# A change to a kernel

A Trainium2 kernel in raw Bass. Each change is traced through the code before it is run; then its result is given, and at the end why.

## The inputs

From the reference program:

~~~python
D_MODEL = 1024
BATCH = 1
SEQ = 512
DEPTH = 1
GRID_W = 64
CTX_LEN = 256
MIX_W = D_MODEL
NA_HEADS = 8
NA_HEAD_DIM = 64
NA_W = NA_HEADS * NA_HEAD_DIM
NA_KH = 8
NA_KW = 16
SGU_GROUPS = 8
SGU_W = MIX_W - NA_W
SGU_GROUP_DIM = SGU_W // SGU_GROUPS
SGU_CHUNK = 128
IN_COLS = 3 * NA_W + 2 * SGU_W
N_GROUPS = 4
EXPERTS_PER_GROUP = 4
N_EXPERTS = N_GROUPS * EXPERTS_PER_GROUP
TOP_K = 2
D_EXPERT = D_MODEL // 2
N_MOD = 6
EPS = 1e-6
DEPTH_2 = 2
D_MIX = D_MODEL
D_CONV = D_MIX // 4
D_LRU = D_MIX // 4
D_ATTN = D_MIX // 2
CONV_KERNEL = 31
LRU_HEADS = 4
LRU_HEAD_DIM = D_LRU // LRU_HEADS
LRU_CONV = 4
LRU_C = 8.0
HEAD_DIM = 64
N_Q_HEADS = D_ATTN // HEAD_DIM
N_KV_HEADS = 2
GQA_REP = N_Q_HEADS // N_KV_HEADS
KV_DIM = N_KV_HEADS * HEAD_DIM
WINDOW = 128
BLOCK = 128
REL_BUCKETS = 32
REL_MAX_DIST = 128
D_FF = 2816
ALPHA = (2.0 * DEPTH_2) ** 0.25
BETA = (8.0 * DEPTH_2) ** -0.25
LN_EPS = 1e-5
D_IN = 2 * D_CONV + 2 * D_LRU + D_ATTN + 2 * KV_DIM
def setup_inputs(seed=0):
    out = dict(first_inputs(seed))
    for name, value in second_inputs(seed + 1).items():
        if name != "x":
            out[name + "_2"] = value
    return out
def setup_inputs(seed=0):
    import zlib
    import numpy as np
    out = dict(_drawn_inputs(seed))
    spreads = {}
    factors = {'q_gain': 8.0,
     'k_gain': 8.0,
     'rpb': 8.0,
     'sgu_ln': 200.0,
     'sgu_b': 200.0,
     'out_gain': 16.587,
     'rg_b': 200.0,
     're_b': 200.0,
     'conv_dw_b_2': 8.0,
     'conv_ln_g_2': 3.138,
     'conv_ln_b_2': 8.0,
     'lru_conv_b_2': 3.857,
     'lru_ba_2': 64.0,
     'lru_bx_2': 31.638,
     'attn_sinks_2': 23.436,
     'rg_w': 2.889,
     're_w': 3.533,
     'w1': 2.746,
     'rel_bias_2': 2.782}
    for name, (base, spread) in spreads.items():
        noise = np.random.default_rng([zlib.crc32(name.encode()), seed]).standard_normal(out[name].shape)
        drawn = base * np.exp(spread * noise) if base else spread * noise
        out[name] = __import__('jax').numpy.asarray(drawn.astype(out[name].dtype))
    for name, factor in factors.items():
        out[name] = (out[name] * factor).astype(out[name].dtype)
    return out
~~~

## The kernel

This version passes the check below. Parts that the changes do not touch are left out, as marked.

~~~python
import concourse.bass as bass
from concourse import mybir
from contextlib import ExitStack
import numpy as np
import math
f32 = mybir.dt.float32
f32r = mybir.dt.float32r
ALU = mybir.AluOpType
ACT = mybir.ActivationFunctionType
AX = mybir.AxisListType
ds = bass.ds
P = 128
SEQ = 512
D = 1024
KC = D // P
TB = SEQ // P
HALF = 512
# ... lines 18 to 34 left out
NEG = -1e30
# ... lines 36 to 53 left out
GROUPS, EPG, EXPERTS = 4, 4, 16
D_EXP = 512
MAX_BLOCKS = 23
N_WIN = 4 * 7
AW = 512
AN = D // AW
N_FIRST = N_WIN + 8
class Tile:
    def __init__(self, at, pairs=0):
        self.at, self.pairs, self.slot = at, pairs, at % 2
# ... lines 64 to 69 left out
        self.nc, self.A, self.PS = nc, A, PS
        self.rows = nc.dram_tensor("dist_rows", [QH, P, DIST], f32, kind="Internal").ap()
        self.bucket_hot, self.relb = room[0:32, 0, 0:DIST], room[0:32, 0, DIST:DIST + QH]
        self.mask, self.by_dist = room[:, 0, HALF:HALF + DIST], room[:, 1, 0:DIST]
        self.wide = room[0:32, 1, HALF:HALF + P]
        self.loaded, self.widened, self.product, self.ready, self.stored = [sem("dist_" + n) for n in ("loaded", "widened", "product", "ready", "stored")]
# ... lines 76 to 95 left out
def shared(nc, ctx):
    S = Shared()
    sb = lambda n, shape, dt=f32: ctx.enter_context(nc.sbuf_tensor(n, shape, dt))
    sem = lambda n: ctx.enter_context(nc.semaphore(n))
    S.xtok = sb("xtok", [P, TB, D])
    S.xT_hi = sb("xT_hi", [P, KC, SEQ], f32r)
    S.xT_lo = sb("xT_lo", [P, KC, SEQ], f32r)
    S.raw = sb("w_raw", [P, 2, D])
    S.whi = sb("w_part_hi", [P, 2, D], f32r)
    S.wlo = sb("w_part_lo", [P, 2, D], f32r)
    S.ident = sb("identity", [P, P])
    S.PS = ctx.enter_context(nc.psum_tensor("PS", [P, 8, 512], f32))
    S.w_loaded = [sem("w_loaded0"), sem("w_loaded1")]
    S.w_hi, S.w_lo, S.w_used = sem("w_hi_ready"), sem("w_lo_ready"), sem("w_used")
    return S
def first_block(nc, ctx0, S, A, stop=None):
    xtok, xT_hi, xT_lo, raw, whi, wlo, ident, PS = S.xtok, S.xT_hi, S.xT_lo, S.raw, S.whi, S.wlo, S.ident, S.PS
# ... lines 113 to 115 left out
    def sem(n):
        own_sems.append(nc.alloc_semaphore(n))
        return own_sems[-1]
    def sb(c, n, shape, dt=f32):
        return c.enter_context(nc.sbuf_tensor(n, shape, dt))
# ... lines 121 to 137 left out
    XT = (xT_hi, xT_lo)
# ... lines 139 to 141 left out
    ssum = sb(ctx, "sum_of_squares", [P, 8])
    tmp = sb(ctx, "evac_tmp1", [P, 2, SEQ])
# ... lines 144 to 146 left out
    v_rows = nc.dram_tensor("v_rows", [SEQ, HALF], f32, kind="Internal").ap()
    ys = nc.dram_tensor("expert_rows", [MAX_BLOCKS * P, D], f32, kind="Internal").ap()
    xs_rows = nc.dram_tensor("slot_rows", [(MAX_BLOCKS + 1) * P, D], f32, kind="Internal").ap()
# ... lines 150 to 164 left out
    late_rows = nc.dram_tensor("late_rows", [3, D], f32, kind="Internal").ap()
# ... lines 166 to 184 left out
        def _(pool):
            nc.gpsimd.memset(rpad[:, :], 0.0)
            nc.gpsimd.memset(eps6[:, :], EPS)
            pool.drain().then_inc(s_rps, 1)
# ... lines 189 to 286 left out
    HC = (hc_hi, hc_lo)
    def chunk(i):
        kc, of_ctx = i % KC, i // KC
        src = PS[:, 4 + kc // 2, kc % 2 * CTX:(kc % 2 + 1) * CTX] if of_ctx else PS[:, kc, :]
# ... lines 291 to 293 left out
        src, b, s, (hi, _), full = chunk(i)
# ... lines 295 to 299 left out
        nc.scalar.activation(hi, src, ACT.Identity, bias=b, scale=s).then_inc(hi1, 1)
    def modulate_dve(dve, i):
        src, b, s, (hi, lo), full = chunk(i)
# ... lines 303 to 316 left out
        def _(sp):
            w_in_tile = lambda n: load_tile(sp, Tile(n), A["w_in"][0, n % 4 * 2 * P:(n % 4 + 1) * 2 * P, cols[n // 4] * HALF:(cols[n // 4] + 1) * HALF].rearrange("(k p) n -> p k n", p=P))
            w_in_tile(0)
            w_in_tile(1)
            sp.dma_start(xn[:, TB:, :], A["ctx"][0].rearrange("(b p) d -> p b d", p=P)).then_inc(s_ctx, 16)
            sp.dma_start(ln_row[:, :], A["sgu_ln"][0].partition_broadcast(P)).then_inc(s_row, 16)
            sp.dma_start(qk_gain[:, :], A["qk_gainT"]).then_inc(s_row, 16)
            for n in range(2, N_WIN):
                w_in_tile(n)
# ... lines 326 to 500 left out
    with nc.Block() as block:
        @block.sync
        def _(sp):
            sp.dma_start(wsT[:, :, :], A["sgu_wT"]).then_inc(s_w, 16)
            sp.dma_start(bsT[:, :], A["sgu_bT"]).then_inc(s_w, 16)
            for b in range(TB):
                for j in range(2):
                    src = bass.AP(v_rows.tensor, (4 * j * GRID + W_FROM[b]) * HALF, [[GRID * HALF, 4], [HALF, WCOLS], [1, HALF]])
                    sp.dma_start(v_win[b][:, j * HALF:(j + 1) * HALF], src).then_inc(s_vw, 16)
            sp.wait_ge(s_vw, 16 * 2 * TB)
# ... lines 511 to 600 left out
    S.distance_rows = DistanceRows(nc, raw, sem, A, PS)
# ... lines 602 to 605 left out
    with nc.Block() as block:
        @block.gpsimd
        def _(pool):
            nc.gpsimd.memset(vs[:, 0:2, :], 0.0).then_inc(s_z, 1)
        @block.sync
        def _(sp):
            S.distance_rows.loads(sp)
            sp.wait_ge(s_z, 1)
            sp.dma_start(ys[MIN_BLOCKS * P:, :].rearrange("(j p) d -> p j d", p=P),
                         vs[:, 0:2, :].rearrange("p a n -> p (a n)").unsqueeze(1).to_broadcast([P, MAX_BLOCKS - MIN_BLOCKS, D])).then_inc(s_zd, 16)
            S.distance_rows.stores(sp)
            for n in range(2):
                w_out_tile(sp, n)
            sp.wait_ge(s_zd, 16)
# ... lines 620 to 678 left out
        def _(dve):
# ... lines 680 to 701 left out
            def finish(u):
                h = u // 2
                dve.wait_ge(a_o, u + 1)
                at = u % 2 * 2
# ... lines 706 to 719 left out
    with nc.Block() as block:
        @block.gpsimd
        def _(pool):
            nc.gpsimd.memset(sqb[:, 0:2, :], 0.0).then_inc(s_z2, 1)
            pool.wait_ge(s_z2, 1)
            pool.dma_start(xs_rows.rearrange("(j p) d -> p j d", p=P),
                           sqb[:, 0:2, :].rearrange("p a n -> p (a n)").unsqueeze(1).to_broadcast([P, MAX_BLOCKS + 1, D])).then_inc(s_xsz, 16)
            pool.wait_ge(s_xsz, 16)
        @block.sync
        def _(sp):
            for n in range(2, 8):
                w_out_tile(sp, n)
# ... lines 732 to 805 left out
        def _(pe):
            def transposes(i):
                kc = MERGE_ORDER[i]
                src = ug if kc >= 4 else ona
# ... lines 810 to 841 left out
    moe = ExitStack()
    hf = sb(moe, "h_ffn", [P, TB, D])
    slots = sb(moe, "slots", [P, 2, TB])
    slot_i = sb(moe, "slot_index", [P, 2, TB], mybir.dt.int32)
    gates = sb(moe, "gates", [P, 2, TB])
    gf_row = sb(moe, "gf_row", [P, D])
    plan = sb(moe, "plan", [P, 32], mybir.dt.int32)
    RAW, PART, FIRST, NT = 12, 6, 8, 12
    raw_more = sb(moe, "expert_w_raw", [P, RAW - 2, D])
    e_ld = [sem(f"ex_loaded{k}") for k in range(RAW)]
    def e_raw(s):
        s %= RAW
        return raw_more[:, s, :] if s < RAW - 2 else raw[:, s - RAW + 2, :]
    def load_up(sp, s, e, n):
        src = A["w1" if n < 4 else "w3"][0, e, n % 4 * 2 * P:(n % 4 + 1) * 2 * P, :].rearrange("a (p k) n -> p (a k) n", p=P)
        sp.dma_start(e_raw(s).rearrange("p (a n) -> p a n", n=D_EXP), src).then_inc(e_ld[s % RAW], 16)
# ... lines 858 to 1063 stand in the diff
    class At:
        def __init__(self, j, n, back=0, turns=None):
            self.first = isinstance(j, int) and j == back
            self.n = n
            self.slot = n if self.first else FIRST + n
            turns = turns if turns is not None else 0 if self.first else j - (1 + back)
# ... lines 1070 to 1072 left out
            self.loads = turns * 16 + 16 * (self.slot // RAW + 1)
    def tail(engine):
        near, last = [engine.value_load(plan[0:1, at:at + 1], min_val=EXPERTS - 2, max_val=MAX_BLOCKS) for at in (26, 25)]
        return lambda n: At(None, n, turns=near), lambda n: At(None, n, turns=last), last
    def wait_lo(engine, t):
        engine.wait_ge(e_lo, t.done)
# ... lines 1079 to 1097 stand in the diff
                load_down(sp, FIRST + 8 + k, slice(0, 1), k)
            with sp.Fori(2, n_blocks) as j:
                e = sp.value_load(plan[0:1, ds(j, 1)], min_val=0, max_val=EXPERTS - 1)
                for n in range(8):
                    wait_lo(sp, At(j, n, 1))
                    load_up(sp, FIRST + n, ds(e, 1), n)
# ... lines 1104 to 1107 left out
                for k in range(4):
                    wait_lo(sp, At(j, 8 + k, 1))
                    load_down(sp, FIRST + 8 + k, ds(e, 1), k)
            sp.wait_ge(e_xt, n_blocks)
            rows(n_blocks)
            e = sp.value_load(plan[0:1, ds(n_blocks - 1, 1)], min_val=0, max_val=EXPERTS - 1)
# ... lines 1114 to 1128 stand in the diff
            def up(t):
                n = t.n
                wait_lo(pe, t)
                for kk in range(2):
                    kc = n % 4 * 2 + kk
                    last = product(PS[:, 2 + n // 4, :], XS, (slice(None), kc), (e_whi(t.slot), e_wlo(t.slot)), (slice(None), slice(kk * D_EXP, (kk + 1) * D_EXP)), kc == 0, kc == KC - 1)
                last.then_inc(e_used, 1)
            def down(t, k):
                wait_lo(pe, t)
                for h in range(2):
                    last = product(PS[:, 6 + h, :], HT, (slice(None), k), (e_whi(t.slot), e_wlo(t.slot)), (slice(None), slice(h * HALF, (h + 1) * HALF)), k == 0, k == KE - 1)
                last.then_inc(e_used, 1)
            def hidden_T(n):
# ... lines 1142 to 1155 stand in the diff
                for n in range(8):
                    up(At(j, n))
# ... lines 1158 to 1164 stand in the diff
                    down(At(j, 8 + k), k)
            pe.wait_ge(e_hd, n_blocks + 1)
            hidden_T(n_blocks)
            pe.wait_ge(e_hl, n_blocks)
            pe.wait_ge(e_y, n_blocks)
# ... lines 1170 to 1172 left out
        def _(act):
            def store(n, done):
                act.wait_ge(e_used, done)
                act.wait_ge(e_st, 16 * n)
                nc.scalar.activation(yb[:, :], PS[:, 6:8, :].rearrange("p a n -> p (a n)"), ACT.Copy).then_inc(e_y, 1)
                act.wait_ge(e_y, n + 1)
                act.dma_start(ys[ds(n * P - P, P), :], yb[:, :]).then_inc(e_st, 16)
            def hi(t):
                act.wait_ge(e_ld[t.slot % RAW], t.loads)
                if not (t.first and t.n < PART):
                    act.wait_ge(e_used, t.free)
                nc.scalar.activation(e_whi(t.slot), e_raw(t.slot), ACT.Copy).then_inc(e_hi, 1)
            def rows_hi(n):
                act.wait_ge(e_xt, n)
                nc.scalar.activation(xs_hi[:, :, :].rearrange("p k n -> p (k n)"), PS[:, 0:2, :].rearrange("p a n -> p (a n)"), ACT.Copy).then_inc(e_xh, 1)
            def hidden_hi(n):
                act.wait_ge(e_tr, n)
                nc.scalar.activation(hT_hi[:, :, :].rearrange("p k n -> p (k n)"), PS[:, 4, :], ACT.Copy).then_inc(e_hh, 1)
            def silu(n, t):
# ... lines 1192 to 1202 stand in the diff
                hi(At(j, 0))
                hi(At(j, 1))
                if first:
                    silu(1, At(0, 3))
                    for n in range(2, 5):
                        hi(At(j, n))
                act.wait_ge(e_used, At(j, 7, 1).done)
# ... lines 1210 to 1228 left out
            act.wait_ge(e_st, 16 * n_blocks + 16)
            act.sem_inc(e_all, 1)
        @block.vector
        def _(dve):
            V = nc.vector
            lo = expert_lo
            def rows_lo(n):
                dve.wait_ge(e_xh, n)
                V.tensor_tensor(xs_lo[:, :, :].rearrange("p k n -> p (k n)"), PS[:, 0:2, :].rearrange("p a n -> p (a n)"), xs_hi[:, :, :].rearrange("p k n -> p (k n)").bitcast(f32), ALU.subtract).then_inc(e_xl, 1)
            def hidden(n, t):
                dve.wait_ge(e_sl, n)
                dve.wait_ge(e_used, t.done)
                V.tensor_tensor(hid[:, :], sl[:, :], PS[:, 3, :], ALU.mult).then_inc(e_hd, 1)
            def hidden_lo(n):
                dve.wait_ge(e_hh, n)
                V.tensor_tensor(hT_lo[:, :, :].rearrange("p k n -> p (k n)"), PS[:, 4, :], hT_hi[:, :, :].rearrange("p k n -> p (k n)").bitcast(f32), ALU.subtract).then_inc(e_hl, 1)
# ... lines 1245 to 1257 stand in the diff
                hidden(j, At(j, 7, 1))
                rows_lo(j + 1)
                for n in range(5 if first else 2, 7):
                    lo(At(j, n))
                hidden_lo(j)
# ... lines 1263 to 1279 left out
    with nc.Block() as block:
        @block.gpsimd
        def _(pool):
            pool.wait_ge(e_all, 1)
            for b in range(TB):
                for k, d in ((0, yA), (1, yB)):
                    nc.gpsimd.indirect_dma_start(out=d[:, b, :], out_offset=None, in_=ys[:, :], in_offset=bass.IndirectOffsetOnAxis(ap=slot_i[:, k, b:b + 1], axis=0)).then_inc(s_ga[b], 16)
        @block.vector
        def _(dve):
            V = nc.vector
            for b in range(TB):
                dve.wait_ge(s_first, b + 1)
                V.scalar_tensor_tensor(yB[:, b, :], yB[:, b, :], gates[:, 1, b:b + 1], yA[:, b, :], ALU.mult, ALU.add)
                dve.drain()
                V.tensor_tensor(yB[:, b, :], yB[:, b, :], gf_row[:, :], ALU.mult)
                dve.drain()
                V.tensor_tensor(xtok[:, b, :], xtok[:, b, :], yB[:, b, :], ALU.add)
        @block.scalar
        def _(act):
            for b in range(TB):
                act.wait_ge(s_ga[b], 32)
                nc.scalar.activation(yA[:, b, :], yA[:, b, :], ACT.Copy, scale=gates[:, 0, b:b + 1]).then_inc(s_first, 1)
# ... lines 1302 to 1311 left out
CUT = SEQ // 2
class Part:
    def __init__(self, n, hi, lo, used, free, first=0, turns=0):
        self.n, self.hi, self.lo = n, hi, lo
        self.made = n + 1 + 4 * turns
        self.room = n - 3 + 4 * turns
        self.loads = 16 * (n // 4 + 1) + 16 * turns
        self.used, self.first = used + 4 * turns, first
        self.free = free + 4 * turns if free else None
def second_block(nc, ctx, S, A, out):
    xtok, xT_hi, xT_lo, ident, PS = S.xtok, S.xT_hi, S.xT_lo, S.ident, S.PS
    whi, wlo = S.whi, S.wlo
    def sem(n):
        return ctx.enter_context(nc.semaphore(n))
    def sb(c, n, shape, dt=f32):
        return c.enter_context(nc.sbuf_tensor(n, shape, dt))
# ... lines 1328 to 1348 left out
    XT = (xT_hi, xT_lo)
# ... lines 1350 to 1360 left out
    FIRST = [0, 66, 88, 154, 220, 242]
# ... lines 1362 to 1369 left out
    def ffn_tile(s, k, h=None, turns=0):
# ... lines 1371 to 1373 left out
        if k < 2 * UP_HEAD:
            at = FC - 12 + 2 * (k - 2)
# ... lines 1376 to 1378 left out
        if k < 64:
            at = 2 * (k - 60)
# ... lines 1381 to 1431 left out
    def sums(b, h):
        at = xtok[:, b, h * HALF:(h + 1) * HALF]
# ... lines 1434 to 1449 left out
    def ln_finish_dve(dve, s, half, rows_done=None):
        at = slice(2 * half, 2 * half + 2)
# ... lines 1452 to 1468 left out
        for kc in (0, 4, 1, 5, 2, 6, 3, 7):
# ... lines 1470 to 1472 left out
    def turn_act(act, s, half, kc):
        src, cols = turned(half, kc)
# ... lines 1475 to 1479 left out
    def turn_dve(dve, s, half, kc):
        src, cols = turned(half, kc)
# ... lines 1482 to 1488 left out
        def _(pool):
            nc.gpsimd.memset(eps[:, :], LN_EPS)
            nc.gpsimd.memset(ones_ch[:, :], 1.0 / 256.0)
    def ffn(s):
# ... lines 1493 to 1495 left out
        with ExitStack() as c:
# ... lines 1497 to 1515 left out
            with nc.Block() as block:
                @block.sync
                def _(sp):
# ... lines 1519 to 1530 left out
                    if final:
                        rows = out[0].rearrange("(b p) d -> p b d", p=P)
# ... lines 1533 to 1706 left out
    def mixer(s):
# ... lines 1708 to 1711 left out
        with ExitStack() as c:
# ... lines 1713 to 1759 left out
            with nc.Block() as block:
# ... lines 1761 to 1880 left out
                def _(dve):
# ... lines 1882 to 1900 left out
                    def tap(k, half=None):
                        at = slice(0, SEQ) if half is None else slice(half * CUT, (half + 1) * CUT)
                        for ch in range(2):
                            rows = glu[:, ch, at.start + k:at.stop + k]
# ... lines 1905 to 1980 left out
            with nc.Block() as block:
                @block.sync
                def _(sp):
                    for n in range(4):
                        load_tile(sp, Unplaced(TO(0).n + n), mout_src(l, n))
                @block.gpsimd
                def _(pool):
                    pool.wait_ge(m["tanh_out"], l + 1)
                    nc.gpsimd.tensor_tensor(xc[:, :, :], xc[:, :, :], i_g[:, :, :], ALU.mult)
                    pool.drain()
                    nc.gpsimd.tensor_scalar(i_g[:, :, :], th[:, :, :], 1.0, None, ALU.add).then_inc(m["divisor"], 1)
                @block.tensor
                def _(pe):
                    def scores(u):
                        p, at = u % 2, 2 * (u % 2)
                        if u >= 2:
                            pe.wait_ge(m["scores_read"], U + u - 1)
                        for b in range(TB):
                            k0 = P if b == 0 else 0
                            out, rows, keys = PS[:, at + b // 2, b % 2 * BAND + k0:(b % 2 + 1) * BAND], slice(b * P, (b + 1) * P), slice(b * P - P + k0, (b + 1) * P)
# ... lines 2001 to 2152 left out
                def _(sp):
                    for n in range(4, N_MOUT):
                        load_tile(sp, TO(n), mout_src(l, n))
                    ahead.load(sp)
# ... lines 2157 to 2247 left out
def constants():
    i = np.arange(P)
    at = np.arange(3 * P)
# ... lines 2251 to 2254 left out
    back = 2 * P - 1 - at
    kcol = np.arange(WCOLS)[None, :]
    starts = [(np.clip(QCOLS * b + np.arange(P) % QCOLS - KW // 2, 0, GRID - KW)[:, None], W_FROM[b]) for b in (0, 1, 3)]
    wide = lambda row: np.ascontiguousarray(np.broadcast_to(row.astype(np.float32), (P, row.size)))
    return {
# ... lines 2260 to 2266 stand in the diff
    }
PAIRS = [h for c in range(4) for h in (c, c + 4)]
def laid_out(inputs):
    g = lambda n: np.asarray(inputs[n])
    c = np.ascontiguousarray
    A = {n: g(n) for n in (
# ... lines 2273 to 2287 left out
    rows = [g("conv_dw_w_2")] + [g(n)[:, None] for n in ("conv_dw_b_2", "conv_ln_g_2", "conv_ln_b_2")] + [g("lru_conv_w_2")] + [
# ... lines 2289 to 2292 left out
def build(nc, A, out):
    with ExitStack() as ctx:
        S = shared(nc, ctx)
        first_block(nc, ctx, S, A)
        second_block(nc, ctx, S, A, out)
def kernel(**inputs):
# ... lines 2299 to 2301 left out
    arrays, A = {}, {}
    for name, a in laid_out(inputs).items():
        arrays["in_" + name] = a
        A[name] = nc.dram_tensor("in_" + name, a.shape, mybir.dt.from_np(a.dtype), kind="ExternalInput").ap()
# ... lines 2306 to 2308 left out
~~~

## The check

Each version is built for the chip and then run in the instruction-level simulator with its race detector on. The run must end, and the outputs must be finite and agree with the reference within bounds. A version can fail by a data race, a semaphore race, a deadlock, NaN or inf, wrong values, a read of memory that it has not written, or a refusal by the build. The simulator fills memory that was never written with NaN and refuses most reads of bytes that still belong to an earlier tile. The race detector takes semaphore waits and drains, with what follows from them, as order. Queue order serves between TensorE's matmuls and transposes, except in the row-tile case below; on another engine it does not order a compute instruction's write after an earlier compute instruction's read, whatever the distance. It also counts as data races, when nothing orders them, two engines on one PSUM bank and 32-partition quadrant, reads included; two matmuls from different row tiles of one tiling mode into one bank and quadrant; and two Pool instructions in which different Q7 cores both read or both write the same 16 partitions, the cores being counted from each operand's start partition. A wait on an engine's compute instruction covers its earlier compute instructions. Most reads of SBUF or PSUM bytes last written under another tensor's name are refused, padding included.

## Change 1, to the kernel above

~~~diff
--- before.py
+++ after.py
@@ -858,206 +858,13 @@
     def load_down(sp, s, e, k):
         src = A["w2"][0, e, k * P:(k + 1) * P, :].rearrange("a (k p) n -> p (a k) n", p=P)
         sp.dma_start(e_raw(s).rearrange("p (a n) -> p a n", n=D), src).then_inc(e_ld[s % RAW], 16)
-    rt = ExitStack()
-    shf_row, scf_row = sb(rt, "shf_row", [P, D]), sb(rt, "scf_row", [P, D])
-    late_loaded, gf_loaded = sem("late_rows_loaded"), sem("gf_row_loaded")
-    hfT = sb(rt, "hfT", [P, KC, SEQ])
-    rw = sb(rt, "router_w", [P, KC, 20])
-    rb = sb(rt, "router_b", [P, 20])
-    lower = sb(rt, "before", [P, P])
-    ones = sb(rt, "ones_rt", [P, P])
-    first4 = sb(rt, "first4", [P, 4])
-    jrow = sb(rt, "block_numbers", [P, 24])
-    lg = sb(rt, "logits", [P, TB, 20])
-    r4 = sb(rt, "r4", [P, 8, TB, 4])
-    r1 = sb(rt, "r1", [P, 12, TB])
-    r16 = sb(rt, "r16", [P, 6, TB, 16])
-    cnt = sb(rt, "counts", [P, 9, 16])
-    jmore = sb(rt, "block_constants", [P, 2, 24])
-    bj = sb(rt, "by_block", [P, 24, 16])
-    bjf = sb(rt, "by_block_sum", [P, 32])
-    q_ld, q_n, q_tr, q_ev, q_lg, q_e1, q_e2, q_m, q_rk, q_x, q_ev_v = [sem("rt_" + n) for n in ("loaded", "norm", "tr", "evac", "logits", "exp1", "exp2", "mask", "rank", "in", "evac_v")]
-    with nc.Block() as block:
-        @block.sync
-        def _(sp):
-            for k, row in enumerate((shf_row, scf_row)):
-                sp.dma_start(row[:, :], late_rows[k, :].partition_broadcast(P)).then_inc(late_loaded, 16)
-            for d, n in ((rw[:, :, :], "router_w"), (lower[:, :], "before"), (first4[:, :], "first4"), (jrow[:, :], "jrow")):
-                sp.dma_start(d, A[n]).then_inc(q_ld, 16)
-            sp.dma_start(rb[:, 0:4], A["rg_b"][0].partition_broadcast(P)).then_inc(q_ld, 16)
-            sp.dma_start(gf_row[:, :], late_rows[2, :].partition_broadcast(P)).then_inc(gf_loaded, 16)
-            sp.dma_start(rb[:, 4:20], A["re_b"][0].rearrange("g e -> (g e)").partition_broadcast(P)).then_inc(q_ld, 16)
-            for n in range(FIRST):
-                load_up(sp, n, slice(0, 1), n)
-            for n in range(RAW - FIRST):
-                load_up(sp, FIRST + n, slice(1, 2), n)
-        @block.gpsimd
-        def _(pool):
-            nc.gpsimd.memset(ones[:, :], 1.0)
-            nc.gpsimd.memset(r16[:, 5, 0, :], 1.0)
-            pool.drain().then_inc(q_x, 1)
-        @block.scalar
-        def _(act):
-            for kc in range(0, KC, 2):
-                act.wait_ge(q_tr, kc + 1)
-                nc.scalar.activation(hfT[:, kc, :], PS[:, kc, :], ACT.Copy).then_inc(q_ev, 1)
-            act.wait_ge(q_e1, 1)
-            nc.scalar.activation(r4[:, 1, :, :], r4[:, 0, :, :], ACT.Exp).then_inc(q_e2, 1)
-            act.wait_ge(q_e1, 2)
-            nc.scalar.activation(r1[:, 6, :], r1[:, 5, :], ACT.Exp).then_inc(q_e2, 1)
-        @block.tensor
-        def _(pe):
-            for b in range(TB):
-                pe.wait_ge(q_n, b + 1)
-                for kc in range(KC):
-                    last = nc.tensor.transpose(PS[:, kc, b * P:(b + 1) * P], hf[:, b, kc * P:(kc + 1) * P], ident[:, :])
-                    if b == TB - 1:
-                        last.then_inc(q_tr, 1)
-            pe.wait_ge(q_ev, KC // 2)
-            pe.wait_ge(q_ev_v, KC // 2)
-            pe.wait_ge(q_ld, 96)
-            for b in range(TB):
-                for kc in range(KC):
-                    last = nc.tensor.matmul(PS[:, b, 0:20], hfT[:, kc, b * P:(b + 1) * P], rw[:, kc, :], start=kc == 0, stop=kc == KC - 1)
-            last.then_inc(q_lg, 1)
-            pe.wait_ge(q_m, 1)
-            for b in range(TB):
-                for a in range(b):
-                    nc.tensor.matmul(PS[:, 4 + b, 0:16], ones[:, :], r16[:, 2, a, :], start=a == 0, stop=False)
-                nc.tensor.matmul(PS[:, 4 + b, 0:16], lower[:, :], r16[:, 2, b, :], start=b == 0, stop=True)
-            for b in range(TB):
-                last = nc.tensor.matmul(PS[:, 0, 0:16], ones[:, :], r16[:, 2, b, :], start=b == 0, stop=b == TB - 1)
-            last.then_inc(q_rk, 1)
-        @block.vector
-        def _(dve):
-            V = nc.vector
-            TT, TS = V.tensor_tensor, V.tensor_scalar
-            dr = dve.drain
-            V.reciprocal(ssum[:, 0:TB], ssum[:, 0:TB])
-            dr()
-            dve.wait_ge(late_loaded, 32)
-            for b in range(TB):
-                V.scalar_tensor_tensor(hf[:, b, :], xtok[:, b, :], ssum[:, b:b + 1], scf_row[:, :], ALU.mult, ALU.mult)
-            dr()
-            for b in range(TB):
-                TT(hf[:, b, :], hf[:, b, :], shf_row[:, :], ALU.add).then_inc(q_n, 1)
-            for kc in range(1, KC, 2):
-                dve.wait_ge(q_tr, kc + 1)
-                V.tensor_copy(hfT[:, kc, :], PS[:, kc, :]).then_inc(q_ev_v, 1)
-            dve.wait_ge(q_x, 1)
-            dve.wait_ge(q_ld, 96)
-            TS(cnt[:, 8, :], jrow[:, 0:16], float(P), None, ALU.mult)
-            TS(jmore[:, 0, :], jrow[:, :], -float(EXPERTS), None, ALU.add)
-            V.scalar_tensor_tensor(jmore[:, 1, :], jrow[:, :], float(EXPERTS), jrow[:, :], ALU.is_lt, ALU.mult)
-            dve.wait_ge(q_lg, 1)
-            TT(lg[:, :, :], PS[:, 0:TB, 0:20], rb[:, :].unsqueeze(1).to_broadcast([P, TB, 20]), ALU.add)
-            dr()
-            b4 = lambda a: a.unsqueeze(2).to_broadcast([P, TB, 4])
-            def first_max(src, top, hot, t):
-                V.tensor_reduce(top, src, AX.X, ALU.max)
-                dr()
-                TT(t, src, b4(top), ALU.is_equal)
-                dr()
-                TT(t, t, first4[:, :].unsqueeze(1).to_broadcast([P, TB, 4]), ALU.mult)
-                dr()
-                V.tensor_reduce(r1[:, 11, :], t, AX.X, ALU.max)
-                dr()
-                TT(hot, t, b4(r1[:, 11, :]), ALU.is_equal)
-                dr()
-            first_max(lg[:, :, 0:4], r1[:, 0, :], r4[:, 2, :, :], r4[:, 7, :, :])
-            TT(r4[:, 0, :, :], lg[:, :, 0:4], b4(r1[:, 0, :]), ALU.subtract)
-            dr().then_inc(q_e1, 1)
-            for g in range(GROUPS):
-                hot_g = r4[:, 2, :, g:g + 1].to_broadcast([P, TB, 4])
-                TT(r4[:, 3 if g == 0 else 7, :, :], lg[:, :, 4 + 4 * g:8 + 4 * g], hot_g, ALU.mult)
-                dr()
-                if g:
-                    TT(r4[:, 3, :, :], r4[:, 3, :, :], r4[:, 7, :, :], ALU.add)
-                    dr()
-            first_max(r4[:, 3, :, :], r1[:, 1, :], r4[:, 4, :, :], r4[:, 7, :, :])
-            TS(r4[:, 5, :, :], r4[:, 4, :, :], NEG, None, ALU.mult)
-            dr()
-            TT(r4[:, 5, :, :], r4[:, 5, :, :], r4[:, 3, :, :], ALU.add)
-            dr()
-            first_max(r4[:, 5, :, :], r1[:, 2, :], r4[:, 6, :, :], r4[:, 7, :, :])
-            TT(r1[:, 5, :], r1[:, 2, :], r1[:, 1, :], ALU.subtract)
-            dr().then_inc(q_e1, 1)
-            for k, hot_e in ((0, 4), (1, 6)):
-                for g in range(GROUPS):
-                    TT(r16[:, k, :, 4 * g:4 * g + 4], r4[:, hot_e, :, :], r4[:, 2, :, g:g + 1].to_broadcast([P, TB, 4]), ALU.mult)
-            dr()
-            TT(r16[:, 2, :, :], r16[:, 0, :, :], r16[:, 1, :, :], ALU.add)
-            dr().then_inc(q_m, 1)
-            dve.wait_ge(q_e2, 2)
-            V.tensor_reduce(r1[:, 7, :], r4[:, 1, :, :], AX.X, ALU.add)
-            TS(r1[:, 8, :], r1[:, 6, :], 1.0, None, ALU.add)
-            dr()
-            TT(r1[:, 8, :], r1[:, 8, :], r1[:, 7, :], ALU.mult)
-            dr()
-            V.reciprocal(gates[:, 0, :], r1[:, 8, :])
-            dr()
-            TT(gates[:, 1, :], gates[:, 0, :], r1[:, 6, :], ALU.mult)
-            dve.wait_ge(q_rk, 1)
-            V.tensor_copy(cnt[:, 0, :], PS[:, 0, 0:16])
-            dr()
-            for k in range(1, 4):
-                TS(cnt[:, 1 + k, :], cnt[:, 0, :], float(P * k), None, ALU.is_gt)
-            TS(r16[:, 4, :, :], PS[:, 4:8, 0:16], float(P), None, ALU.is_ge)
-            TT(r16[:, 3, :, :], PS[:, 4:8, 0:16], cnt[:, 8, :].unsqueeze(1).to_broadcast([P, TB, 16]), ALU.add)
-            dr()
-            TT(cnt[:, 1, :], cnt[:, 2, :], cnt[:, 3, :], ALU.add)
-            dr()
-            TT(cnt[:, 1, :], cnt[:, 1, :], cnt[:, 4, :], ALU.add)
-            dr()
-            V.tensor_tensor_scan(cnt[:, 5, :], r16[:, 5, 0, :], cnt[:, 1, :], 0.0, ALU.mult, ALU.add)
-            dr()
-            TT(cnt[:, 6, :], cnt[:, 5, :], cnt[:, 1, :], ALU.subtract)
-            dr()
-            TT(cnt[:, 6, :], cnt[:, 6, :], jrow[:, 0:16], ALU.subtract)
-            dr()
-            TS(cnt[:, 7, :], cnt[:, 6, :], float(EXPERTS - 1), float(P), ALU.add, ALU.mult)
-            dr()
-            TT(r16[:, 4, :, :], r16[:, 4, :, :], cnt[:, 7, :].unsqueeze(1).to_broadcast([P, TB, 16]), ALU.mult)
-            dr()
-            TT(r16[:, 3, :, :], r16[:, 3, :, :], r16[:, 4, :, :], ALU.add)
-            dr()
-            for k in range(2):
-                TT(r16[:, 4, :, :], r16[:, 3, :, :], r16[:, k, :, :], ALU.mult)
-                dr()
-                V.tensor_reduce(slots[:, k, :], r16[:, 4, :, :], AX.X, ALU.add)
-                dr()
-            V.tensor_copy(slot_i[:, :, :], slots[:, :, :])
-            TT(bj[:, :, :], cnt[:, 5, :].unsqueeze(1).to_broadcast([P, 24, 16]), jmore[:, 0, :].unsqueeze(2).to_broadcast([P, 24, 16]), ALU.is_le)
-            dr()
-            V.tensor_reduce(bjf[:, 0:24], bj[:, :, :], AX.X, ALU.add)
-            dr()
-            V.scalar_tensor_tensor(bjf[:, 0:24], bjf[:, 0:24], float(EXPERTS - 1), jmore[:, 1, :], ALU.min, ALU.add)
-            TS(bjf[:, 24:25], cnt[:, 5, 15:16], float(EXPERTS), None, ALU.add)
-            TS(bjf[:, 25:26], cnt[:, 5, 15:16], float(EXPERTS - 1), None, ALU.add)
-            TS(bjf[:, 26:27], cnt[:, 5, 15:16], float(EXPERTS - 2), None, ALU.add)
-            dr()
-            TS(bjf[:, 0:24], bjf[:, 0:24], float(EXPERTS - 1), None, ALU.min)
-            dr()
-            V.tensor_copy(plan[:, 0:27], bjf[:, 0:27])
-            dve.wait_ge(gf_loaded, 16)
-    rt.close()
-    ex = ExitStack()
-    KE = D_EXP // P
+    xs_tok = sb(moe, "slot_tokens", [P, D])
     flat_hi, flat_lo = (t[:, :, :].rearrange("p k n -> p (k n)").rearrange("p (s n) -> p s n", n=D) for t in (xT_hi, xT_lo))
     def part(flat, more, s):
         s %= PART
         return flat[:, s, :] if s < 4 else more[:, s - 4, :]
     e_whi = lambda s: part(flat_hi, whi, s)
     e_wlo = lambda s: part(flat_lo, wlo, s)
-    xs_tok = sb(ex, "slot_tokens", [P, D])
-    xs_hi = sb(ex, "rows_T_hi", [P, KC, P], f32r)
-    xs_lo = sb(ex, "rows_T_lo", [P, KC, P], f32r)
-    sl = sb(ex, "silu_e", [P, D_EXP])
-    hid = sb(ex, "hidden_e", [P, D_EXP])
-    hT_hi = sb(ex, "hidden_T_hi", [P, KE, P], f32r)
-    hT_lo = sb(ex, "hidden_T_lo", [P, KE, P], f32r)
-    yb = sb(ex, "y_buf", [P, D])
-    XS, HT = (xs_hi, xs_lo), (hT_hi, hT_lo)
     e_hi, e_lo, e_used, e_sc, e_xs, e_xt, e_xh, e_xl, e_sl, e_hd, e_tr, e_hh, e_hl, e_y, e_st, e_all = [
         sem("ex_" + n) for n in ("hi", "lo", "used", "rows_scattered", "rows_loaded", "rows_tr", "rows_hi", "rows_lo", "silu", "hid", "tr",
                                  "hT_hi", "hT_lo", "y", "store", "all_stored")]
@@ -1079,19 +886,260 @@
     def expert_lo(t):
         nc.vector.wait_ge(e_hi, t.done)
         nc.vector.tensor_tensor(e_wlo(t.slot), e_raw(t.slot), e_whi(t.slot).bitcast(f32), ALU.subtract).then_inc(e_lo, 1)
+    rt = ExitStack()
+    shf_row, scf_row = gf_row[:, :], tmp[:, :, :].rearrange("p a n -> p (a n)")
+    shf_loaded, scf_loaded, gf_loaded = sem("shf_row_loaded"), sem("scf_row_loaded"), sem("gf_row_loaded")
+    hfT = sb(rt, "hfT", [P, KC, SEQ])
+    hf_hi, hf_lo = sb(rt, "h_ffn_hi", [P, TB, D], f32r), sb(rt, "h_ffn_lo", [P, TB, D], f32r)
+    in_first = sb(rt, "first_slots_hot", [P, TB, P], f32r)
+    rw = sb(rt, "router_w", [P, KC, 20])
+    rbT = sb(rt, "router_b", [20, 1])
+    lower = sb(rt, "before", [P, P])
+    ones = sb(rt, "ones_rt", [P, P])
+    first4 = sb(rt, "first4", [P, 4])
+    jrow = sb(rt, "block_numbers", [P, P])
+    lgT = sb(rt, "logitsT", [20, SEQ])
+    SETS = TB * (1 + GROUPS)
+    r80 = sb(rt, "r80", [P, 6, SETS, 4])
+    top = sb(rt, "set_tops", [P, 4, SETS])
+    r1 = sb(rt, "r1", [P, 4, TB])
+    r16 = sb(rt, "r16", [P, 8, TB, 16])
+    unit16 = sb(rt, "ones_row", [P, 16])
+    cnt = sb(rt, "counts", [P, 6, 16])
+    jk = sb(rt, "slot_constants", [P, 2, 16])
+    over = sb(rt, "over", [P, 16, 3])
+    jmore = sb(rt, "block_constants", [P, 2, 24])
+    bj = sb(rt, "by_block", [P, 24, 16])
+    bjf = sb(rt, "by_block_sum", [P, 32])
+    q_ld, q_n, q_tr, q_ev, q_ev_v, q_lgT, q_lgT_out, q_lg, q_e1, q_e2, q_m, q_rk, q_x, q_hh, q_slots, q_in, q_xs = [sem("rt_" + n) for n in (
+        "loaded", "norm", "tr", "evac", "evac_v", "logitsT", "logitsT_out", "logits", "exp_in", "exp_out", "mask", "rank", "ones_set", "rows_hi", "slots", "first_hot", "first_rows")]
+    with nc.Block() as block:
+        @block.sync
+        def _(sp):
+            sp.dma_start(scf_row, late_rows[1, :].partition_broadcast(P)).then_inc(scf_loaded, 16)
+            for d, n in ((rw[:, :, :], "router_w"), (lower[:, :], "before"), (first4[:, :], "first4"), (jrow[:, :], "jrow")):
+                sp.dma_start(d, A[n]).then_inc(q_ld, 16)
+            sp.dma_start(rbT[0:4, :], A["rg_b"][0].unsqueeze(1)).then_inc(q_ld, 16)
+            sp.dma_start(rbT[4:20, :], A["re_b"][0].rearrange("g e -> (g e)").unsqueeze(1)).then_inc(q_ld, 16)
+            for n in range(FIRST):
+                load_up(sp, n, slice(0, 1), n)
+            for n in range(RAW - FIRST):
+                load_up(sp, FIRST + n, slice(1, 2), n)
+            sp.wait_ge(q_n, TB)
+            sp.dma_start(gf_row[:, :], late_rows[2, :].partition_broadcast(P)).then_inc(gf_loaded, 16)
+        @block.gpsimd
+        def _(pool):
+            nc.gpsimd.memset(ones[:, :], 1.0)
+            nc.gpsimd.memset(unit16[:, :], 1.0)
+            nc.gpsimd.memset(r16[:, 4, 0, :], 0.0)
+            pool.drain().then_inc(q_x, 1)
+            pool.wait_ge(q_slots, 1)
+            for k in range(2):
+                for b in range(TB):
+                    nc.gpsimd.indirect_dma_start(out=xs_rows[:, :], out_offset=bass.IndirectOffsetOnAxis(ap=slot_i[:, k, b:b + 1], axis=0), in_=hf[:, b, :], in_offset=None).then_inc(e_sc, 16)
+        @block.scalar
+        def _(act):
+            def expert_hi(n):
+                t = At(0, n)
+                act.wait_ge(e_ld[t.slot % RAW], t.loads)
+                nc.scalar.activation(e_whi(t.slot), e_raw(t.slot), ACT.Copy).then_inc(e_hi, 1)
+            act.dma_start(shf_row, late_rows[0, :].partition_broadcast(P)).then_inc(shf_loaded, 16)
+            for kc in range(0, KC, 2):
+                act.wait_ge(q_tr, kc + 1)
+                nc.scalar.activation(hfT[:, kc, :], PS[:, kc, :], ACT.Copy).then_inc(q_ev, 1)
+            for b in range(TB):
+                act.wait_ge(q_n, b + 1)
+                nc.scalar.activation(hf_hi[:, b, :], hf[:, b, :], ACT.Copy).then_inc(q_hh, 1)
+            act.wait_ge(q_lgT, 1)
+            nc.scalar.activation(lgT[:, :], PS[0:20, 0, :], ACT.Identity, bias=rbT[:, 0:1]).then_inc(q_lgT_out, 1)
+            for n in range(3):
+                expert_hi(n)
+            act.wait_ge(q_e1, 2)
+            nc.scalar.activation(r1[:, 2, :], r1[:, 1, :], ACT.Exp).then_inc(q_e2, 1)
+            nc.scalar.activation(r80[:, 5, 0:TB, :], r80[:, 4, 0:TB, :], ACT.Exp).then_inc(q_e2, 1)
+            for n in range(3, PART):
+                expert_hi(n)
+            for h in range(2):
+                act.wait_ge(q_in, h + 1)
+                nc.scalar.activation(xs_tok[:, h * HALF:(h + 1) * HALF], PS[:, 6 + h, :], ACT.Copy).then_inc(q_xs, 1)
+        @block.tensor
+        def _(pe):
+            for b in range(TB):
+                pe.wait_ge(q_n, b + 1)
+                for kc in range(KC):
+                    last = nc.tensor.transpose(PS[:, kc, b * P:(b + 1) * P], hf[:, b, kc * P:(kc + 1) * P], ident[:, :])
+                    if b == TB - 1:
+                        last.then_inc(q_tr, 1)
+            pe.wait_ge(q_ld, 96)
+            for kc in range(KC):
+                pe.wait_ge(q_ev_v if kc % 2 else q_ev, kc // 2 + 1)
+                last = nc.tensor.matmul(PS[0:20, 0, :], rw[:, kc, :], hfT[:, kc, :], start=kc == 0, stop=kc == KC - 1)
+            last.then_inc(q_lgT, 1)
+            pe.wait_ge(q_lgT_out, 1)
+            for b in range(TB):
+                last = nc.tensor.transpose(PS[:, 1, b * 20:(b + 1) * 20], lgT[:, b * P:(b + 1) * P], ident[0:20, 0:20])
+            last.then_inc(q_lg, 1)
+            pe.wait_ge(q_x, 1)
+            pe.wait_ge(q_m, 1)
+            masks = r16[:, 2, :, :].rearrange("p b n -> p (b n)")
+            nc.tensor.matmul(PS[:, 4, 0:TB * 16], ones[:, :], masks, start=True, stop=True)
+            nc.tensor.matmul(PS[:, 5, 0:TB * 16], lower[:, :], masks, start=True, stop=True).then_inc(q_rk, 1)
+            pe.wait_ge(q_hh, TB)
+            pe.wait_ge(q_slots, 2)
+            for h in range(2):
+                for b in range(TB):
+                    for part in (hf_hi, hf_lo):
+                        last = nc.tensor.matmul(PS[:, 6 + h, :], in_first[:, b, :], part[:, b, h * HALF:(h + 1) * HALF], start=b == 0 and part is hf_hi, stop=b == TB - 1 and part is hf_lo)
+                last.then_inc(q_in, 1)
+        @block.vector
+        def _(dve):
+            V = nc.vector
+            TT, TS, STT = V.tensor_tensor, V.tensor_scalar, V.scalar_tensor_tensor
+            dr = dve.drain
+            V.reciprocal(ssum[:, 0:TB], ssum[:, 0:TB])
+            dr()
+            dve.wait_ge(scf_loaded, 16)
+            def scaled(b):
+                STT(hf[:, b, :], xtok[:, b, :], ssum[:, b:b + 1], scf_row, ALU.mult, ALU.mult)
+            def shifted(b):
+                TT(hf[:, b, :], hf[:, b, :], shf_row, ALU.add).then_inc(q_n, 1)
+            scaled(0)
+            dve.wait_ge(shf_loaded, 16)
+            for b in range(TB):
+                if b + 1 < TB:
+                    scaled(b + 1)
+                else:
+                    dr()
+                shifted(b)
+            for kc in range(1, KC, 2):
+                dve.wait_ge(q_tr, kc + 1)
+                V.tensor_copy(hfT[:, kc, :], PS[:, kc, :]).then_inc(q_ev_v, 1)
+            dve.wait_ge(q_ld, 96)
+            TS(jk[:, 0, :], jrow[:, 0:16], float(P), None, ALU.mult)
+            TS(jk[:, 1, :], jrow[:, 0:16], -float(P), float(P * (EXPERTS - 1)), ALU.mult, ALU.add)
+            TS(jmore[:, 0, :], jrow[:, 0:24], -float(EXPERTS), None, ALU.add)
+            STT(jmore[:, 1, :], jrow[:, 0:24], float(EXPERTS), jrow[:, 0:24], ALU.is_lt, ALU.mult)
+            for b in range(TB):
+                dve.wait_ge(q_hh, b + 1)
+                TT(hf_lo[:, b, :], hf[:, b, :], hf_hi[:, b, :].bitcast(f32), ALU.subtract)
+            four = lambda a: a.unsqueeze(2).to_broadcast([P, SETS, 4])
+            lg, hot_1, hot_2, work = [r80[:, k, :, :] for k in range(4)]
+            top_1, top_2, gap, which = [top[:, k, :] for k in range(4)]
+            def first_max(src, best, hot):
+                V.tensor_reduce(best, src, AX.X, ALU.max)
+                dr()
+                TT(work, src, four(best), ALU.is_equal)
+                dr()
+                TT(work, work, first4[:, :].unsqueeze(1).to_broadcast([P, SETS, 4]), ALU.mult)
+                dr()
+                V.tensor_reduce(which, work, AX.X, ALU.max)
+                dr()
+                TT(hot, work, four(which), ALU.is_equal)
+                dr()
+            of_group = lambda t: t.rearrange("p (b s) e -> p b (s e)", b=TB)
+            dve.wait_ge(q_lg, 1)
+            V.tensor_copy(lg.rearrange("p s e -> p (s e)"), PS[:, 1, 0:SETS * 4])
+            dr()
+            first_max(lg, top_1, hot_1)
+            hot_g = of_group(hot_1)[:, :, 0:4]
+            V.tensor_copy(r16[:, 3, :, :].rearrange("p b (g e) -> p b g e", e=4), hot_g.unsqueeze(3).to_broadcast([P, TB, 4, 4]))
+            STT(r80[:, 4, :, :], hot_1, NEG, lg, ALU.mult, ALU.add)
+            dr()
+            first_max(r80[:, 4, :, :], top_2, hot_2)
+            for k, hot in ((0, hot_1), (1, hot_2)):
+                TT(r16[:, k, :, :], of_group(hot)[:, :, 4:20], r16[:, 3, :, :], ALU.mult)
+            TT(gap, top_2, top_1, ALU.subtract)
+            dr()
+            TT(r16[:, 2, :, :], r16[:, 0, :, :], r16[:, 1, :, :], ALU.add)
+            dr().then_inc(q_m, 1)
+            by_set = lambda t: t.rearrange("p (b s) -> p b s", b=TB)
+            TT(r80[:, 5, 0:TB, :], by_set(gap)[:, :, 1:5], hot_g, ALU.mult)
+            TT(r80[:, 4, 0:TB, :], of_group(lg)[:, :, 0:4], by_set(top_1)[:, :, 0:1].to_broadcast([P, TB, 4]), ALU.subtract).then_inc(q_e1, 1)
+            dr()
+            V.tensor_reduce(r1[:, 1, :], r80[:, 5, 0:TB, :], AX.X, ALU.add).then_inc(q_e1, 1)
+            dve.wait_ge(q_rk, 1)
+            of_block = PS[:, 4, 0:TB * 16].rearrange("p (b n) -> p b n", b=TB)
+            earlier = r16[:, 4, :, :]
+            V.tensor_copy(earlier[:, 1, :], of_block[:, 0, :])
+            dr()
+            for b in (2, 3):
+                TT(earlier[:, b, :], earlier[:, b - 1, :], of_block[:, b - 1, :], ALU.add)
+                dr()
+            TT(cnt[:, 0, :], earlier[:, 3, :], of_block[:, 3, :], ALU.add)
+            TT(r16[:, 5, :, :], PS[:, 5, 0:TB * 16].rearrange("p (b n) -> p b n", b=TB), earlier, ALU.add)
+            dr()
+            TT(over[:, :, :], cnt[:, 0, :].unsqueeze(2).to_broadcast([P, 16, 3]), jk[:, 0, 1:4].unsqueeze(1).to_broadcast([P, 16, 3]), ALU.is_gt)
+            dr()
+            V.tensor_reduce(cnt[:, 1, :], over[:, :, :], AX.X, ALU.add)
+            TT(r16[:, 6, :, :], r16[:, 5, :, :], jk[:, 0, :].unsqueeze(1).to_broadcast([P, TB, 16]), ALU.add)
+            dr()
+            V.tensor_tensor_scan(cnt[:, 2, :], unit16[:, :], cnt[:, 1, :], 0.0, ALU.mult, ALU.add)
+            dr()
+            TT(cnt[:, 3, :], cnt[:, 2, :], cnt[:, 1, :], ALU.subtract)
+            dr()
+            STT(cnt[:, 4, :], cnt[:, 3, :], float(P), jk[:, 1, :], ALU.mult, ALU.add)
+            dr()
+            STT(r16[:, 7, :, :], r16[:, 5, :, :], float(P), cnt[:, 4, :].unsqueeze(1).to_broadcast([P, TB, 16]), ALU.is_ge, ALU.mult)
+            dr()
+            TT(r16[:, 6, :, :], r16[:, 6, :, :], r16[:, 7, :, :], ALU.add)
+            dr()
+            TT(r16[:, 0:2, :, :].rearrange("p k b n -> p k (b n)"), r16[:, 0:2, :, :].rearrange("p k b n -> p k (b n)"),
+               r16[:, 6, :, :].rearrange("p b n -> p (b n)").unsqueeze(1).to_broadcast([P, 2, TB * 16]), ALU.mult)
+            dr()
+            V.tensor_reduce(slots[:, :, :].rearrange("p k b -> p (k b)"), r16[:, 0:2, :, :].rearrange("p k b n -> p (k b) n"), AX.X, ALU.add)
+            dr()
+            V.tensor_copy(slot_i[:, :, :], slots[:, :, :]).then_inc(q_slots, 1)
+            TT(r1[:, 0, :], slots[:, 0, :], slots[:, 1, :], ALU.min)
+            dr()
+            TT(in_first[:, :, :], jrow[:, :].unsqueeze(1).to_broadcast([P, TB, P]), r1[:, 0, :].unsqueeze(2).to_broadcast([P, TB, P]), ALU.is_equal).then_inc(q_slots, 1)
+            TT(bj[:, :, :], cnt[:, 2, :].unsqueeze(1).to_broadcast([P, 24, 16]), jmore[:, 0, :].unsqueeze(2).to_broadcast([P, 24, 16]), ALU.is_le)
+            dr()
+            V.tensor_reduce(bjf[:, 0:24], bj[:, :, :], AX.X, ALU.add)
+            dr()
+            STT(bjf[:, 0:24], bjf[:, 0:24], float(EXPERTS - 1), jmore[:, 1, :], ALU.min, ALU.add)
+            for at, more in ((24, 0), (25, 1), (26, 2)):
+                TS(bjf[:, at:at + 1], cnt[:, 2, 15:16], float(EXPERTS - more), None, ALU.add)
+            dr()
+            TS(bjf[:, 0:24], bjf[:, 0:24], float(EXPERTS - 1), None, ALU.min)
+            dr()
+            V.tensor_copy(plan[:, 0:27], bjf[:, 0:27])
+            for n in range(2):
+                expert_lo(At(0, n))
+            dve.wait_ge(q_e2, 2)
+            V.tensor_reduce(r1[:, 1, :], r80[:, 5, 0:TB, :], AX.X, ALU.add)
+            TS(r1[:, 3, :], r1[:, 2, :], 1.0, None, ALU.add)
+            dr()
+            TT(r1[:, 3, :], r1[:, 3, :], r1[:, 1, :], ALU.mult)
+            dr()
+            V.reciprocal(gates[:, 0, :], r1[:, 3, :])
+            dr()
+            TT(gates[:, 1, :], gates[:, 0, :], r1[:, 2, :], ALU.mult)
+            for n in range(2, 4):
+                expert_lo(At(0, n))
+            dve.wait_ge(gf_loaded, 16)
+    rt.close()
+    ex = ExitStack()
+    KE = D_EXP // P
+    xs_hi = sb(ex, "rows_T_hi", [P, KC, P], f32r)
+    xs_lo = sb(ex, "rows_T_lo", [P, KC, P], f32r)
+    sl = sb(ex, "silu_e", [P, D_EXP])
+    hid = sb(ex, "hidden_e", [P, D_EXP])
+    hT_hi = sb(ex, "hidden_T_hi", [P, KE, P], f32r)
+    hT_lo = sb(ex, "hidden_T_lo", [P, KE, P], f32r)
+    yb = sb(ex, "y_buf", [P, D])
+    XS, HT = (xs_hi, xs_lo), (hT_hi, hT_lo)
     with nc.Block() as block:
         @block.sync
         def _(sp):
             def rows(j):
                 sp.dma_start(xs_tok[:, :], xs_rows[ds(j * P, P), :]).then_inc(e_xs, 16)
-            n_blocks = sp.value_load(plan[0:1, 24:25], min_val=EXPERTS, max_val=MAX_BLOCKS)
-            Near, Last, before_last = tail(sp)
-            sp.wait_ge(e_sc, 16 * 2 * TB)
-            rows(0)
             for n in range(RAW - FIRST, FIRST):
                 wait_lo(sp, At(0, n - RAW + FIRST))
                 load_up(sp, FIRST + n, slice(1, 2), n)
+            n_blocks = sp.value_load(plan[0:1, 24:25], min_val=EXPERTS, max_val=MAX_BLOCKS)
+            Near, Last, before_last = tail(sp)
             sp.wait_ge(e_xt, 1)
+            sp.wait_ge(e_sc, 16 * 2 * TB)
             rows(1)
             for k in range(4):
                 wait_lo(sp, At(0, k + 4))
@@ -1114,15 +1162,11 @@
             for k in range(4):
                 wait_lo(sp, Near(k))
                 load_down(sp, FIRST + k, ds(e, 1), k)
-        @block.gpsimd
-        def _(pool):
-            for k in range(2):
-                for b in range(TB):
-                    nc.gpsimd.indirect_dma_start(out=xs_rows[:, :], out_offset=bass.IndirectOffsetOnAxis(ap=slot_i[:, k, b:b + 1], axis=0), in_=hf[:, b, :], in_offset=None).then_inc(e_sc, 16)
         @block.tensor
         def _(pe):
-            def rows_T(n):
-                pe.wait_ge(e_xs, 16 * n)
+            def rows_T(n, more):
+                if more:
+                    pe.wait_ge(e_xs, 16 * n - 16)
                 for kc in range(KC):
                     last = nc.tensor.transpose(PS[:, kc // 4, (kc % 4) * P:(kc % 4 + 1) * P], xs_tok[:, kc // 2 * 2 * P:(kc // 2 + 1) * 2 * P].rearrange("t (p k) -> t k p", k=2)[:, kc % 2, :], ident[:, :])
                 last.then_inc(e_xt, 1)
@@ -1142,14 +1186,14 @@
                 for k in range(KE):
                     last = nc.tensor.transpose(PS[:, 4, k * P:(k + 1) * P], hid[:, k * P:(k + 1) * P], ident[:, :])
                 last.then_inc(e_tr, 1)
+            rows_T(1, False)
             n_blocks = pe.value_load(plan[0:1, 24:25], min_val=EXPERTS, max_val=MAX_BLOCKS)
             Near, Last, before_last = tail(pe)
-            rows_T(1)
             pe.wait_ge(e_xl, 1)
             for n in range(FIRST):
                 up(At(0, n))
                 if n == 5:
-                    rows_T(2)
+                    rows_T(2, True)
             with pe.Fori(1, n_blocks) as j:
                 pe.wait_ge(e_hd, j + 1)
                 pe.wait_ge(e_xl, j + 1)
@@ -1158,7 +1202,7 @@
                     if n == 0:
                         hidden_T(j)
                     if n == 5:
-                        rows_T(j + 2)
+                        rows_T(j + 2, True)
                 pe.wait_ge(e_hl, j)
                 pe.wait_ge(e_y, j)
                 for k in range(KE):
@@ -1192,11 +1236,9 @@
                 act.wait_ge(e_used, t.done)
                 act.wait_ge(e_hd, n)
                 nc.scalar.activation(sl[:, :], PS[:, 2, :], ACT.Silu).then_inc(e_sl, 1)
+            rows_hi(1)
             n_blocks = act.value_load(plan[0:1, 24:25], min_val=EXPERTS, max_val=MAX_BLOCKS)
             Near, Last, before_last = tail(act)
-            for n in range(PART):
-                hi(At(0, n))
-            rows_hi(1)
             for n in range(PART, FIRST):
                 hi(At(0, n))
             def turn(j, first):
@@ -1245,13 +1287,11 @@
             V.sem_inc(e_st, 16)
             V.sem_inc(e_y, 1)
             V.sem_inc(e_hd, 1)
+            rows_lo(1)
+            for n in range(4, FIRST):
+                lo(At(0, n))
             n_blocks = dve.value_load(plan[0:1, 24:25], min_val=EXPERTS, max_val=MAX_BLOCKS)
             Near, Last, before_last = tail(dve)
-            for n in range(6):
-                lo(At(0, n))
-            rows_lo(1)
-            for n in (6, 7):
-                lo(At(0, n))
             def turn(j, first):
                 for n in range(5 if first else 2):
                     lo(At(j, n))
@@ -2260,7 +2300,7 @@
         "ident": np.eye(P, dtype=np.float32),
         "before": (i[:, None] < i[None, :]).astype(np.float32),
         "first4": wide(np.array([4, 3, 2, 1])),
-        "jrow": wide(np.arange(24)),
+        "jrow": wide(np.arange(P)),
         "nb_mask": np.ascontiguousarray(np.stack([np.where((kcol + f >= start) & (kcol + f < start + KW), 0, NEG) for start, f in starts], 1).astype(np.float32)),
         "distance_mask": np.ascontiguousarray(np.broadcast_to(np.where((back >= 0) & (back < P), 0, NEG).astype(np.float32), (P, DIST))),
         "bucket_hot": (bucket[None, :] == np.arange(REL_BUCKETS)[:, None]).astype(np.float32),
~~~

### Trace

1. The diff, in order.
 - `xs_tok` moves from `ex` to `moe`; the other `ex` buffers stay below the routing block.
 - The router block is rewritten. `shf_row` becomes `gf_row`, `scf_row` becomes `tmp`, and logits are made transposed in `PS[0:20, 0]` and turned into bank 1. Ranks go to banks 4 and 5, and the first block's rows are picked by matmul into banks 6 and 7.
 - New buffers are `hf_hi`, `hf_lo`, `in_first`, `lgT`, `r80`, `top`, `over`, `jk` and `unit16`; there are new `q_*` semaphores.
 - The Pool scatter, `expert_hi` 0..5 and `expert_lo` 0..3 move into this block.
 - In the expert block, `rows(0)` goes, `rows_T` gets `more`, and `hi`, `lo` and `rows_*` starts shift. Constant `jrow` widens to 128.

2. Space, per partition.
 - Shared: 16384 + 32768 + 8192 + 16384 + 512 = 74240.
 - `moe`: 16384 + 96 + 4096 + 128 + 40960 + 4096 = 65760.
 - `tmp` and `ssum`: 4128.
 - `rt`: 16384 + 32768 + 2048 + 640 + 4 + 512 + 512 + 16 + 512 + 2048 + 1920 + 320 + 64 + 2048 + 64 + 384 + 128 + 192 + 192 + 1536 + 128 = 62420.
 - The sum is 206548. The Trainium skill's SBUF page leaves about 208 KiB, so about 6,300 remain before padding and the tensors in left-out lines. Their sizes are not printed; this stays a residual risk.

3. Can `gf_row` be overwritten while it serves as the shift row? ACT's DMA fills it and DVE waits `shf_loaded` 16. The four `shifted` calls raise `q_n` to 4 on completion. SP does `sp.wait_ge(q_n, TB)` before the gf load, and DVE ends on `gf_loaded`. `late_rows` is stored before this block, as the old loads needed. Closed by the `q_n` wait.

4. `scaled(b+1)` stands between `scaled(b)` and `shifted(b)`, with no drain. Is the read of `hf[b]` ordered? The order is s0, s1, t0, s2, t1, s3, t2, drain, t3. Each read after write has one full DVE op in between, which the Trainium skill's VectorE page lists as removing the stale read. The check's text denies queue order to a write after an earlier read. Here `scaled(b)` reads only `xtok`, `ssum` and `tmp`, so no such pair arises. The adjacent case, b = 3, has `dr()`.

5. PSUM in the logits stage.
 - Matmul kc waits `q_ev` or `q_ev_v` for kc // 2 + 1. kc = 0 waits `q_ev` 1, so bank 0 has been read; kc = 7 waits `q_ev_v` 4, and all banks are then evacuated.
 - ACT reads `PS[0:20, 0]` after `q_lgT`. PE turns into bank 1 after `q_lgT_out`, and DVE copies 80 columns after `q_lg`.
 - Bias `rbT` arrives under `q_ld` 96: four loads plus two is six times 16. PE waited on it before `q_lgT`, so ACT inherits it.
 - The turn uses 20 partitions with `ident[0:20, 0:20]`, giving [128, 20] at columns 20b. Its row tile starts at 0 in all four.

6. Are the routing values equal to the old ones? Token b has sets 5b..5b+4: groups in set 0, experts in 1..4. `first_max` runs over all 20 sets. `hot_g` widened into `r16[3]` masks experts to the chosen group. Gap = second minus first per set, times `hot_g`, summed, is the old `r1[5]`. Group sum of exponentials times (1 + exp gap), inverted, is the old gate.

7. Exp hand-over. DVE writes `r80[5]` and `r80[4]` (`q_e1` 1), drains, and reduces into `r1[1]` (`q_e1` 2). ACT waits 2, reads `r1[1]`, then overwrites `r80[5]`, whose DVE reader is complete. DVE rewrites `r1[1]` only after `q_e2` 2. `r80[4]` is rewritten after the drains in `first_max`.

8. Ranks. The dropped DVE `wait_ge(q_x, 1)` raises the question who orders `unit16` and `r16[:, 4, 0]`. PE waits `q_x` before the matmuls that raise `q_rk`, and DVE waits `q_rk` first. Bank 4 gives per-block counts and bank 5 ranks inside a block; earlier[1] = c0, earlier[2] = c0 + c1, earlier[3] = c0 + c1 + c2, each drained. A rank of at least 128 adds 128·excl + 1920 − 128e, the same as the old (excl − e + 15)·128. `over` compares with 128, 256 and 384, the old thresholds.

9. First-block rows. Expert 0's slots 0..127 are below every other slot (others from 128, overflow from 2048), so the smaller of the two slots suffices. `jrow` now has 128 columns. `in_first` [token, slot] as stationary gives slot rows; empty slots are zero as in `xs_rows`. hi + lo restores the float. PE waits `q_hh` 4 and `q_slots` 2, the latter also covering `hf_lo`. Bank 6 is read by ACT after `q_in` 1 while PE writes bank 7; DVE's reads of the ranks are in banks 4 and 5.

10. Scatter. Pool waits `q_slots` 1, raised by the `slot_i` copy. It reads `hf`, which nobody rewrites here, and the zero fill was waited on in an earlier block. SP waits `e_sc` 128 before `rows(1)`. Neither `hf` nor `slot_i` belongs to `rt`, so its close does not touch in-flight reads.

11. Deadlock in the routing block. SP issues all expert loads before its only wait. ACT makes hi 0..2, then needs `q_e1` 2, which DVE raises without needing later hi. DVE lo 0, 1 need `e_hi` 1, 2; `q_e2` 2 follows; lo 2, 3 need 3, 4, which ACT makes before waiting on `q_in`. PE's `q_slots` 2 precedes DVE's lo calls. No cycle appears. The hi parts land in `xT_hi` and `whi`, whose readers ended with earlier blocks.

12. Expert block counts. `rows(0)` is gone, so `rows(1)` brings `e_xs` to 16 and `rows_T(2, True)` waits 16. `rows_T(j + 2)` waits 16(j + 1); the last trip, j = n_blocks − 1, waits 16·n_blocks, with n_blocks loads issued. `rows_T(1, False)` reads `xs_tok` written by ACT before the block boundary. `rows(1)` waits `e_xt` 1. SP's wait on lo 0..3 is already met. DVE resumes at lo 4 (hi 5 exists), lo 6 waits for ACT's hi 6, which waits for `up(0)`, needing only lo 0 and `e_xl` 1. `rows_lo(1)` comes first, so that closes. The `rows_T(2)` write to banks 0 and 1 follows `e_xl` 1.

13. Names and forms. The PE loop's `part` is local to its function and leaves the outer `part` intact. GpSimd has only memsets in SBUF and DMAs. No DVE instruction takes two PSUM tensors.

14. Weighing. The riskiest new access is the undrained `hf` read in `shifted`, closed by the intervening `scaled(b+1)`; next is the ACT overwrite of `r80[5]`, closed by `q_e1` 2. The unseen part of the space total stays open. The forecast is a pass.

Verdict before the run: it passes the check (chance of passing: 80 in 100).

### Result

The version failed with a data race.

~~~text
RaceCondition: Single-core race (core 0)
READ(h_ffn) without proper synchronization with prior op WRITE(h_ffn) which is DVE instruction #398, but this READ is only synchronized with DVE instructions through #397.
Prior Instruction I-3189 : DVE TensorScalarPtr wait:S[scf_row_loaded]>=16 out=[dt.float32@h_ffn_set:[[4096, 128], [1, 1024]]] in=[dt.float32@xtok_set:[[4096, 128], [1, 1024]], dt.float32@sum_of_squares_set:[[8, 128], [1, 1]], dt.float32@evac_tmp1_set:[[1024, 128], [1, 1024]]] op0=AluOpType.mult reverse0=False op1=AluOpType.mult reverse1=False apply_transpose=False is_tensor_scalar_addr=False is_scalar_tensor_tensor=True is_tensor_tensor_scan=False negate_second_output=False 
Current Instruction I-3192 : DVE TensorTensor out=[dt.float32@h_ffn_set:[[4096, 128], [1, 1024]]] in=[dt.float32@h_ffn_set:[[4096, 128], [1, 1024]], dt.float32@gf_row_set:[[1024, 128], [1, 1024]]] op=AluOpType.add  update:S[rt_norm]++1
~~~

## Trying a fix

The READ is I-3192, `TT(hf[:, b, :], hf[:, b, :], shf_row, ALU.add)` of `shifted(0)`; the WRITE is I-3189, `scaled(0)`, which carries the wait `scf_row_loaded` >= 16. That write is DVE instruction #398, while the read is synchronized only through #397. The new loop runs `scaled(0)`, `scaled(1)`, `shifted(0)`: its `dr()` stands under `else:` and runs only at b = 3. Step 4 took the intervening `scaled(b + 1)` for order, but the check takes only waits and drains. The same holds for b = 1 and 2. The old code drained between the multiplies and the additions. A repair must drain between each `scaled(b)` and `shifted(b)`. Taking the `dr()` out of the `else:` mends every turn and keeps the staggered order. The other printed DVE chains in the block have their drains or waits.

~~~diff
--- before.py
+++ after.py
@@ -1009,6 +1009,5 @@
                 if b + 1 < TB:
                     scaled(b + 1)
-                else:
-                    dr()
+                dr()
                 shifted(b)
             for kc in range(1, KC, 2):
~~~

Every `shifted(b)` now follows a drain that comes after `scaled(b)`, so its read of `hf` is ordered at b = 0 to 3. The three added drains carry no increment, so `q_n` still reaches 4, and no space or cross-engine wait changes. What remains is a second fault hidden behind this early stop: the rewritten routing values, the early Pool scatter, the bank handovers or the moved expert counts. Recounting those found none, so a pass is likely. Chance of passing: 85 in 100.

The patched version passed the check.

The pass confirms that the drains supply the missing order at b = 0 to 2 and that the run met no second fault; the patched version was not run on a chip. The patch cures the fault and keeps the change. The sentence that a repair must drain is too strict: a semaphore wait that covers `scaled(b)` would also order the read. Each drain also makes `scaled(b + 1)` finish before `shifted(b)`, which the read of `hf[:, b, :]` does not need; a `dr()` ahead of `if b + 1 < TB:` would leave that pair free.

## Why change 1 failed

The deciding rule is in the check's text: semaphore waits and drains count as order, and between compute instructions queue order serves only for TensorE's matmuls and transposes, except in the row-tile case. Before the change, one drain between the two loops protected all four rows.

For a chip, the Trainium skill's VectorE page reports that one intervening DVE op removed the stale reads it measured. `scaled(b + 1)` or `shifted(2)` is such an op, so a stale read on a chip is not shown here. The page gives that as a measurement, not as a guarantee, and adds that the vendor's compiler treats a read after a write on one engine as needing a semaphore.

The trace in hindsight. Step 4 reached the exact pair and closed it wrongly. It relied on "one full DVE op in between, which the Trainium skill's VectorE page lists as removing the stale read". That describes chip measurements, while the check admits waits and drains.

The step also read the clause about a write after an earlier read as the only limit, assuming without a check that queue order served a DVE read after write.

Its "adjacent case, b = 3" is false too: t2 stands between s3 and t3. Its count of "one full DVE op" for each pair is also wrong: one op stands between the two at b = 0 and b = 3, but two do at b = 1 (t0, s2) and at b = 2 (t1, s3).

Step 14 called this the riskiest new access and repeated the wrong closure. The byte sums in step 2 and the counts in step 12 hold on recount.

To carry over. When a change interleaves two DVE loops that a single drain used to separate, list every write and its later read and find between them a drain or a semaphore wait that covers the write. An intervening DVE op, though the skill page reports it hides the stale read on trn2, is not order for this race detector.
